# A change to a kernel

A Trainium2 kernel in raw Bass. Each change is traced through the code before it is run; then its result is given, and at the end why.

## The inputs

From the reference program:

~~~python
D_MODEL = 1024
BATCH = 1
SEQ = 256
DEPTH = 2
GRID_W = 64
CTX_LEN = 256
N_EVEN = (DEPTH + 1) // 2
N_ODD = DEPTH // 2
D_FF = 4 * D_MODEL
N_MOD = 6
EPS = 1e-6
F32 = jnp.float32
MLA_HEADS = 8
MLA_NOPE = 64
MLA_ROPE = 32
MLA_V = 64
MLA_QK = MLA_NOPE + MLA_ROPE
MLA_Q_RANK = 3 * D_MODEL // 8
MLA_KV_RANK = D_MODEL // 4
ROPE_THETA = 10000.0
Q_BLOCK = 128
GLA_HEADS = 4
GLA_DK = 64
GLA_DV = 128
GLA_GATE_RANK = 16
GLA_GATE_NORM = 16.0
GLA_CHUNK = 64
GDN_HEADS = 8
GDN_DK = 64
GDN_DV = 128
GDN_CONV = 3
GDN_CHUNK = 64
EVEN_SPLITS = (MLA_Q_RANK, MLA_KV_RANK, MLA_ROPE,
               GLA_HEADS * GLA_DK, GLA_HEADS * GLA_DK, GLA_HEADS * GLA_DV, GLA_HEADS * GLA_DV,
               2 * GLA_GATE_RANK)
EVEN_IN = 2240
MIX_WIDTH = MLA_HEADS * MLA_V + GLA_HEADS * GLA_DV
GDN_QKV = 2 * GDN_HEADS * GDN_DK + GDN_HEADS * GDN_DV
ODD_SPLITS = (GDN_QKV, GDN_HEADS * GDN_DV, 2 * GDN_HEADS, 2 * GDN_HEADS)
ODD_IN = 3104
GDN_WIDTH = GDN_HEADS * GDN_DV
HEAD_DIM = 64
def setup_inputs(seed=0):
    out = dict(first_inputs(seed))
    for name, value in second_inputs(seed + 1).items():
        if name != "x":
            out[name + "_2"] = value
    return out
def setup_inputs(seed=0):
    import zlib
    import numpy as np
    out = dict(_drawn_inputs(seed))
    spreads = {}
    factors = {'mla_q_norm': 8.0,
     'mla_kv_norm': 6.1,
     'gla_gate_bias': 5.291,
     'gla_o_norm': 4.798,
     'gdn_o_norm': 3.016,
     'mem_norm_2': 4.318,
     'b_gate_r_2': 42.192,
     'b_gate_i_2': 8.0,
     'sinks_2': 11.147,
     'norm_kv_2': 8.0}
    for name, (base, spread) in spreads.items():
        noise = np.random.default_rng([zlib.crc32(name.encode()), seed]).standard_normal(out[name].shape)
        drawn = base * np.exp(spread * noise) if base else spread * noise
        out[name] = jnp.asarray(drawn.astype(out[name].dtype))
    for name, factor in factors.items():
        out[name] = (out[name] * factor).astype(out[name].dtype)
    return out
~~~

## The kernel

This version passes the check below. Parts that the changes do not touch are left out, as marked.

~~~python
import numpy as np
import concourse.bass as bass
from concourse import mybir
from contextlib import ExitStack
F32 = mybir.dt.float32
F32R = mybir.dt.float32r
I32 = mybir.dt.int32
ALU = mybir.AluOpType
ACT = mybir.ActivationFunctionType
AX = mybir.AxisListType
P = 128
D = 1024
# ... lines 13 to 15 left out
T = LAT + CTX
TB = T // P
NMOD = 6
# ... lines 19 to 23 left out
QR, KVR = 3 * D // 8, D // 4
QB, KVB = QR // P, KVR // P
GH, GDK, GDV, GRANK = 4, 64, 128, 16
GFB = GH * GDK // P
C = 64
# ... lines 29 to 62 left out
        self.sem = ctx.enter_context(nc.semaphore(name))
        self.total = 0
    def take(self, n=1):
        base = self.total
# ... lines 67 to 121 left out
VECTORS = [("c", 2 * KB), ("ada_b", 2 * NMOD * KB), ("norm1_w", 2 * KB), ("norm2_w", 2 * KB), ("final_norm", KB),
           ("mla_q_norm", QB), ("mla_kv_norm", KVB), ("gla_o_norm", 1), ("gdn_conv_w", 3 * 16), ("gdn_o_norm", 1),
# ... lines 124 to 143 left out
def two_block_kernel(nc, d, out):
    ctx = ExitStack()
    with ctx:
# ... lines 147 to 159 left out
        mix = sb("mix", [P, KB, T])
        mod = sb("mod", [P, 2, NMOD * KB, 2])
        gain = sb("gain", [P, 2, 2, KB, 2])
        rstd = sb("rstd", [P, T])
        tmp = sb("tmp", [P, 2, T])
        with nc.sbuf_tensor("arena", [P, ARENA], F32) as arena:
# ... lines 166 to 179 left out
        def vector(name):
            at, n = VCOL[name]
            return vec[:, at:at + n]
# ... lines 183 to 202 left out
        block_done = sig("block_done")
        evac_act, evac_dve = sig("evac_act"), sig("evac_dve")
        sq_act, sq_dve = sig("squares_act"), sig("squares_dve")
        sums_done, root_done, rstd_done = sig("sums_done"), sig("root_done"), sig("rstd_done")
# ... lines 207 to 245 left out
            def wait(self, pe, t, body=None):
                g = self.first + t
                pe.wait_ge(lo_done[g % AHEAD].sem, after(g // AHEAD + 1, body, 1 / AHEAD))
# ... lines 249 to 295 left out
        def product(pe, dst, lhs, rhs, nk, start=True, stop=True, before=None):
            for k in range(nk):
                if before is not None:
                    before(k)
                last = pe.matmul(dst, lhs(k), rhs(k), start=start and k == 0, stop=stop and k == nk - 1)
            return last
        def split_product(pe, dst, lhs, rhs, nk, start=True, stop=True, before=None):
            for k in range(nk):
                if before is not None:
                    before(k)
                pe.matmul(dst, lhs[0](k), rhs[0](k), start=start and k == 0, stop=False)
                pe.matmul(dst, lhs[0](k), rhs[1](k), start=False, stop=False)
                last = pe.matmul(dst, lhs[1](k), rhs[0](k), start=False, stop=stop and k == nk - 1)
            return last
        def split_products(pe, dsts, lhss, rhs, nk, ready, blocks=None, first=0, end=None):
            end = nk - 1 if end is None else end
            for k in range(nk) if blocks is None else blocks:
                ready(k)
                last = [split_product(pe, dst, tuple((lambda _, x=x: x(k)) for x in lhs), tuple((lambda _, x=x: x(k)) for x in rhs),
                                      1, start=k == first, stop=k == end) for dst, lhs in zip(dsts, lhss)]
            return last
        still = ident.rearrange("p (o c) -> p o c", o=1).broadcast_to((P, 2, P))
        def keep_busy(pe, b, n):
            for _ in range(n):
                pe.matmul(bank[b][:, 0:2 * P].rearrange("p (o c) -> p o c", o=2), ident, still, start=True, stop=True)
# ... lines 321 to 338 left out
        class Norm:
            def __init__(self, src, sq, nk, width, features):
                self.src, self.sq, self.nk, self.w, self.n = src, sq, nk, width, features
                self.take()
                self.sum, self.root, self.rstd = sums_done.take(), root_done.take(), rstd_done.take()
            def take(self):
                self.sa, self.sd = sq_act.take((self.nk + 1) // 2), sq_dve.take(self.nk // 2)
            def act_squares(self, act, ready=None):
                for k in range(0, self.nk, 2):
                    if ready is not None:
                        ready(act, k)
                    nc.scalar.activation(self.sq(k), self.src(k), ACT.Square).then_inc(sq_act.sem, 1)
            def dve_squares(self, dve, ready=None):
                for k in range(1, self.nk, 2):
                    if ready is not None:
                        ready(dve, k)
                    nc.vector.tensor_tensor(self.sq(k), self.src(k), self.src(k), ALU.mult).then_inc(sq_dve.sem, 1)
            def pe_sums(self, pe):
                for k in range(self.nk):
                    if k % 2 == 0:
                        pe.wait_ge(sq_act.sem, self.sa + k // 2 + 1)
                    else:
                        pe.wait_ge(sq_dve.sem, self.sd + k // 2 + 1)
                    last = pe.matmul(BSUM[:, 0:self.w], ones, self.sq(k), start=k == 0, stop=k == self.nk - 1)
                last.then_inc(sums_done.sem, 1)
            def act_root(self, act, eps=True):
                act.wait_ge(sums_done.sem, self.sum + 1)
                nc.scalar.activation(rstd[:, 0:self.w], BSUM[:, 0:self.w], ACT.Ln, scale=1.0 / self.n,
                                     bias=eps_col if eps else 0.0).then_inc(root_done.sem, 1)
                act.wait_ge(root_done.sem, self.root + 1)
                nc.scalar.activation(rstd[:, 0:self.w], rstd[:, 0:self.w], ACT.Exp, scale=-0.5)\
                    .then_inc(rstd_done.sem, 1)
            def wait(self, eng):
                eng.wait_ge(rstd_done.sem, self.rstd + 1)
        class Running(Norm):
            def take(self):
                self.sa, self.added = sq_act.take(self.nk), squares_added.take(self.nk - 2)
            def act_square(self, act, n, src):
                nc.scalar.activation(self.sq(n), src, ACT.Square).then_inc(sq_act.sem, 1)
# ... lines 378 to 383 left out
            def pe_sums(self, pe, more=None):
                if more is not None:
                    pe.matmul(BSUM[:, 0:self.w], ones, more, start=True, stop=False)
                pe.wait_ge(squares_added.sem, self.added + self.nk - 2)
                pe.matmul(BSUM[:, 0:self.w], ones, self.sq(0), start=more is None, stop=False)
                pe.wait_ge(sq_act.sem, self.sa + self.nk)
                pe.matmul(BSUM[:, 0:self.w], ones, self.sq(self.nk - 1), start=False, stop=True).then_inc(sums_done.sem, 1)
        def block_of(x, n, s):
            return x[:, bass.ds(n, 1), s].rearrange("p o t -> p (o t)")
        def root_table():
            nc.scalar.preload_act_table_set("natural_log_exp_and_others")
# ... lines 395 to 397 left out
        class Modulated:
            def __init__(self, layer, which, width, kind):
                self.l, self.which, self.w = layer, which, width
# ... lines 401 to 404 left out
            def halves(self, k):
                for z in range(self.parts):
                    yield slice(z * LAT, (z + 1) * LAT), z, mod[:, self.l, 3 * self.which * KB + k, z:z + 1]
            def dve(self, dve, between=None):
                dve.wait_ge(gains_done.sem, 2 * self.l + self.which + 1)
                self.norm.wait(dve)
                for k in range(KB + 1):
                    if between is not None and k == FIRST:
                        between()
                    if k < KB:
                        for s, z, shift in self.halves(k):
                            ins = nc.vector.scalar_tensor_tensor(
                                out=a[:, k, s], in0=h[:, k, s], scalar=gain[:, self.l, self.which, k, z:z + 1],
                                in1=rstd[:, s], op0=ALU.mult, op1=ALU.mult)
# ... lines 419 to 438 left out
        ADA_A = 2 * KB
# ... lines 440 to 445 left out
        ada_a_tiles = ada_tiles(0, 0, ADA_A)
# ... lines 447 to 492 left out
        EARLY = NMOD * KB - ADA_A
        LATE = NMOD * KB
        PER_BODY = 3
        mod_here = [sig(f"modulation_here{s}") for s in range(PER_BODY)]
        mod_used = sig("modulation_used")
        def conditions(x):
            return x[:, 0:4, :].rearrange("p (z k) t -> p z (k t)", z=2)
        def early_w(e):
            s = e % 2
            return two_blocks(a, 4 + 2 * s)
        def late_w(s):
            if s < 2:
                return two_blocks(mix, 4 + 2 * s)
            return tab[:, TURN_AT:TURN_AT + D]
        assert TURN_AT + D <= NTAB
        def two_blocks(x, k):
            return x[:, k:k + 2, :].rearrange("p k t -> p (k t)")
        def dve_features(dve, w, x, to, unread):
            for z in range(2):
                ins = nc.vector.scalar_tensor_tensor(out=(unread, w)[z], in0=w, scalar=1.0, in1=conditions(x)[:, z, :],
                                                     op0=ALU.mult, op1=ALU.mult, accum_out=to(z))
            ins.then_inc(mod_used.sem, 1)
        def dve_early(dve, e):
            if e == 0:
                dve.wait_ge(silu_done.sem, 2)
# ... lines 518 to 524 stand in the diff
                dve.wait_ge(mod_here[s].sem, EARLY_HERE[s] + 16 * (first + body + 1))
            else:
                dve.wait_ge(mod_here[s].sem, after(EARLY_HERE[s] + 16 * (first + 1), loop, 16 / loop[1]))
            n = EARLY + PER_BODY * first + s
            dve.wait_ge(mod_used.sem, n + PER_BODY * body if loop is None else after(n, loop, PER_BODY / loop[1]))
            unread = two_blocks(a, 2) if first < LATE // PER_BODY - 4 else tmp[:, :, :].rearrange("p u t -> p (u t)")
            dve_features(dve, late_w(s), mix, lambda z: mod[:, 1, bass.ds(body * PER_BODY + (first * PER_BODY + s), 1), z:z + 1]
                         .rearrange("p o z -> p (o z)"), unread)
        def sp_conditions(sp, x, n):
            sp.dma_start(x[:, 0:4, :].rearrange("p k t -> p (k t)"), d["cond"].broadcast_to((P, 2 * D)))\
                .then_inc(mod_here[2].sem, 16)
# ... lines 536 to 539 left out
        def sp_early(sp, e):
            if e >= 2:
                sp.wait_ge(mod_used.sem, e - 1)
            sp.dma_start(early_w(e), d["ada_t"][e]).then_inc(mod_here[e % 2].sem, 16)
        def sp_late(sp, body, first, s, loop):
            n = EARLY + PER_BODY * (first - 1) + s + 1
            if loop is None:
                sp.wait_ge(mod_used.sem, n + PER_BODY * body)
            else:
                sp.wait_ge(mod_used.sem, after(n, loop, PER_BODY / loop[1]))
            at = bass.ds(body * PER_BODY + (EARLY + first * PER_BODY + s), 1)
            sp.dma_start(late_w(s), d["ada_t"][at].rearrange("o p k -> (o p) k")).then_inc(mod_here[s].sem, 16)
        def dve_ada(dve, turned, layer, j0, n):
            if turned is None:
                dve.wait_ge(mod_used.sem, EARLY if layer == 0 else EARLY + LATE)
                src = mod[:, layer, j0:j0 + n, :]
            else:
                dve.wait_ge(ada_turned.sem, turned)
                src = ada_columns(layer, j0, n).rearrange("p (j z) -> p j z", z=2)
            bias = vector("ada_b").rearrange("p (l j) -> p l j", l=2)[:, layer, j0:j0 + n]
            link(dve, nc.vector.tensor_tensor(
                mod[:, layer, j0:j0 + n, :], src, bias.rearrange("p (j o) -> p j o", o=1).broadcast_to((P, n, 2)), ALU.add))
            for which, name in ((0, "norm1_w"), (1, "norm2_w")):
                j = (3 * which + 1) * KB
                if not j0 <= j < j0 + n:
                    continue
                w = vector(name).rearrange("p (l k o) -> p l k o", l=2, o=1)[:, layer].broadcast_to((P, KB, 2))
                nc.vector.scalar_tensor_tensor(out=gain[:, layer, which], in0=mod[:, layer, j:j + KB, :], scalar=1.0,
                                               in1=w, op0=ALU.add, op1=ALU.mult).then_inc(gains_done.sem, 1)
        ada_a = Ada(ada_a_tiles, 0, 0, ADA_A, (6, 7))
        n1 = Modulated(0, 0, T, Norm)
        def pe_begin(pe):
            for t in range(2 * KB):
                if t == KB:
                    pe.wait_ge(loaded.sem, 16 * SMALL)
                    n1.norm.pe_sums(pe)
# ... lines 576 to 580 left out
        cq, ckv, kpe = cv(QB, T), cv(KVB, T), cv(T)
# ... lines 582 to 587 left out
        even_tiles = Tiles(18, lambda t: tile_at(w_even, t))
        glow_tiles = Tiles(2, lambda t: tile_at(d["even_glow"], t, GRANK), KB, GRANK)
        even_blocks = [(i, 0, P, (cq, i) if i < QB else (ckv, i - QB)) for i in range(5)] + [(5, 64, ROPE, (kpe, None))]
# ... lines 591 to 593 left out
        even_lin = Linear(evac_act, len(even_blocks), 4)
        def even_sync(n):
# ... lines 596 to 599 left out
            return t, even_tiles.done(t, units - 1 if last else b), units - b if last else 1, last
        def pe_even_in(pe):
            for n in range(FIRST):
                even_tiles.wait(pe, n)
                even_lin.free(pe, n)
            for ins in split_products(pe, [even_lin.bank(n)[:, :] for n in range(FIRST)], [even_tiles.parts(n) for n in range(FIRST)],
                                      split_x(T), KB, lambda k: n1.ready(pe, k)):
                ins.then_inc(block_done.sem, UNITS)
            for n, (t, c0, m, (dst, i)) in enumerate(even_blocks):
# ... lines 609 to 611 left out
                if even_blocks[n - 1][0] != t:
                    even_tiles.wait(pe, t)
                    if dst is gv:
                        even_tiles.wait(pe, t + 1)
                even_lin.free(pe, n)
                o = even_lin.bank(n)
                if dst is gv:
                    ins = split_product(pe, o[:, 0:256].rearrange("p (b c) -> p b c", b=2), split_x(P, i * P),
                                        even_tiles.two(t), KB)
                else:
# ... lines 622 to 627 stand in the diff
                act.wait_ge(block_done.sem, done)
                o = even_lin.bank(n)
                func = ACT.Copy
                if dst is gv:
                    part = (t - 10) // 2
                    o, to = o[:, 0:256], gv[:, i, part * 256:(part + 1) * 256]
                elif dst is kpe:
                    o, to = o[64:64 + ROPE, :], kpe[64:64 + ROPE, :]
                elif dst is glow:
                    if i == 0:
                        act.wait_ge(pool_filled.sem, 1)
                    o, to = o[0:m, :], glow[0:m, i, :]
                else:
# ... lines 641 to 657 stand in the diff
        ranked = sig("ranked")
        cqn, ckvn = mix[:, 0:QB, :], mix[:, QB:QB + KVB, :]
        swing = cv(2 * T)
        norm_q = Norm(lambda k: cq[:, k, :], lambda k: mix[:, QB + KVB + k, :], QB, T, QR)
        norm_kv = Norm(lambda k: ckv[:, k, :], lambda k: swing[:, k * T:(k + 1) * T], KVB, T, KVR)
        w_uq, w_ukv = cv(QB, MH * MQK), cv(KVB, MH * (NOPE + MV))
        mla_here, mla_mm = sig("mla_weights_here"), sig("mla_mm")
        assert cv.at <= 2 * HIDDEN
        cv.at = 2 * HIDDEN
        qT, kT = cv(MH, T), cv(MH, T)
        vt = arena[:, 0:TB * MH * MV].rearrange("p (b f) -> p b f", b=TB)
        mla_end = cv.at
        NPAIRS, NQUADS = MH // 2, MH // 4
        q_lin = Linear(evac_act, NPAIRS + NQUADS)
        kv_lin = Linear(evac_act, NPAIRS + TB)
        rope_mm, rope_done = sig("rope_mm"), sig("rope_done")
# ... lines 674 to 692 stand in the diff
            pe.wait_ge(mla_here.sem, 32)
            for n in range(NQUADS + NPAIRS):
                if n == 0:
                    pe.wait_ge(ranked.sem, QB)
# ... lines 697 to 704 stand in the diff
                product(pe, kv_lin.bank(n)[:, :], lambda k: w_ukv[:, k, n * P:(n + 1) * P], lambda k: ckvn[:, k, :], KVB)\
                    .then_inc(mla_mm.sem, 1)
            heads = [w_ukv[:, k, MH * NOPE:] for k in range(KVB)]
            for tb in range(TB):
                kv_lin.free(pe, NPAIRS + tb)
                product(pe, kv_lin.bank(NPAIRS + tb)[:, :], lambda k: ckvn[:, k, tb * P:(tb + 1) * P], lambda k: heads[k], KVB)\
                    .then_inc(mla_mm.sem, 1)
            for g in range(4):
                if g == 0:
                    pe.wait_ge(evac_act.sem, q_lin.base + NPAIRS + NQUADS)
# ... lines 715 to 720 left out
        def act_mla_project(act):
            for n in range(NQUADS + NPAIRS):
# ... lines 723 to 732 left out
                ins.then_inc(evac_act.sem, 1)
            for n in range(NPAIRS + TB):
# ... lines 735 to 741 left out
                ins.then_inc(evac_act.sem, 1)
# ... lines 743 to 764 left out
        class Attention:
# ... lines 766 to 771 left out
            def wait(self, eng, s, u):
                if u >= 0:
                    eng.wait_ge(s.sem, self.b[s.sem] + u + 1)
# ... lines 775 to 790 left out
            def pe(self, pe, ready):
                n = len(self.units)
                for i in range(n + 4):
# ... lines 794 to 801 left out
                    if i == 2:
                        keep_busy(pe, 1, 5)
# ... lines 804 to 849 left out
        for q0, k0, kn in ((0, 0, T), (LAT, LAT, CTX)):
            for first in range(0, MH, 2):
                for q in range(q0, q0 + LAT, P):
                    for par in range(2):
                        hd = first + par
                        mla_units.append(dict(q=qT[0:MQK, hd, q:q + P], k=kT[0:MQK, hd, k0:k0 + kn],
                                              v=[vt[:, b, hd * MV:(hd + 1) * MV] for b in range(k0 // P, (k0 + kn) // P)],
                                              rows=slice(par * MV, (par + 1) * MV), out=mix[:, first // 2, q:q + P]))
        mla = Attention(mla_units, room)
        def pe_mla(pe):
            def ready(pe, i):
# ... lines 861 to 864 left out
                if i == 0:
                    pe.wait_ge(evac_act.sem, kv_lin.base + NPAIRS + TB)
# ... lines 867 to 869 left out
        def act_mla(act):
            act.wait_ge(mod_used.sem, EARLY)
# ... lines 872 to 883 left out
        ktok = mix[:, 4:4 + 2 * GFB, :].rearrange("p q (t f) -> p q t f", t=TB)
# ... lines 885 to 898 left out
        def pe_gla(pe):
# ... lines 900 to 948 left out
            for f in range(GH // 2):
# ... lines 950 to 956 left out
                if f == 0:
                    keep_busy(pe, 4, 9)
# ... lines 959 to 971 left out
        def act_gla(act):
# ... lines 973 to 981 left out
            for q in range(2 * GFB):
# ... lines 983 to 986 left out
                nc.scalar.activation(tmp[:, q % 2, :], bank[q][:, :], ACT.Exp, scale=-1.0 / 16).then_inc(G["decays"], 1)
# ... lines 988 to 1005 left out
        def dve_gla(dve):
# ... lines 1007 to 1010 left out
            for q in range(2 * GFB):
# ... lines 1012 to 1015 left out
                link(dve, nc.vector.tensor_tensor(kinv[:, q, :], gk[:, f, :], tmp[:, q % 2, :], ALU.mult))
# ... lines 1017 to 1020 left out
            for q in range(2 * GFB):
                z = q // GFB
                for hh in range(2):
# ... lines 1024 to 1026 left out
                    src = bank[6 + hh][:, :].rearrange("p (t i) -> p t i", t=TB)
                    if z == 0:
                        nc.vector.tensor_tensor(ascore[:, hd], src, mask, ALU.mult).then_inc(G["masked"], 1)
                    else:
                        part = tmp[:, hh, :].rearrange("p (t i) -> p t i", t=TB)
                        link(dve, nc.vector.tensor_tensor(part, src, mask, ALU.mult))
# ... lines 1033 to 1052 left out
            for hd in range(GH):
                dve.wait_ge(G["outs"], hd + 1)
                nc.vector.scalar_tensor_tensor(out=mix[:, 4 + hd, :], in0=gout[:, hd, :], scalar=vector("gla_o_norm"),
                                               in1=gg[:, hd, :], op0=ALU.mult, op1=ALU.mult).then_inc(G["gated"], 1)
            for hd in range(GH):
                dve.wait_ge(G["gated"], hd + 1)
                dve.wait_ge(G["roots"], GH + hd + 1)
                nc.vector.tensor_tensor(mix[:, 4 + hd, :], mix[:, 4 + hd, :], groot[:, hd, :], ALU.mult).then_inc(G["merged"], 1)
# ... lines 1061 to 1158 left out
        class Entry(Residual):
# ... lines 1160 to 1172 left out
            def act_roots(self, act):
                act.wait_ge(sums_done.sem, self.norm.sum + 1)
                nc.scalar.activation(rstd[:, 0:LAT], BSUM[:, 0:LAT], ACT.Ln, scale=1.0 / D, bias=eps_col).then_inc(root_done.sem, 1)
                act.wait_ge(root_done.sem, self.norm.root + 1)
                nc.scalar.activation(rstd[:, 0:LAT], rstd[:, 0:LAT], ACT.Exp, scale=-0.5).then_inc(rstd_done.sem, 1)
                act.wait_ge(entry_root.sem, 2)
                nc.scalar.activation(rstd[:, LAT:T], tmp[:, 0, LAT:T], ACT.Ln, scale=1.0 / D).then_inc(entry_root.sem, 1)
                act.wait_ge(entry_root.sem, 3)
                nc.scalar.activation(rstd[:, LAT:T], rstd[:, LAT:T], ACT.Exp, scale=-0.5).then_inc(entry_root.sem, 1)
# ... lines 1182 to 1188 left out
            def dve_sums(self, dve):
                dve.wait_ge(root_done.sem, self.norm.root + 1)
                nc.vector.tensor_scalar(tmp[:, 0, 0:LAT], BSUM[:, 0:LAT], EPS, EPS * EPS * D, ALU.mult, ALU.add).then_inc(entry_root.sem, 1)
                dve.wait_ge(entry_root.sem, 1)
                nc.vector.tensor_tensor(tmp[:, 0, LAT:T], tmp[:, 0, 0:LAT], BSUM[:, LAT:T], ALU.add).then_inc(entry_root.sem, 1)
            def ready(self, pe, k):
                pe.wait_ge(xl_done.sem, self.x_lo + k + 1)
        class Mlp:
# ... lines 1197 to 1224 left out
            def act(self, act, norm):
                for up, down, res, base in self.parts:
                    def empty(i, n, b):
# ... lines 1228 to 1230 left out
                        nc.scalar.activation(tmp[:, u, 0:self.w], up.lin.bank(b)[:, 0:self.w], ACT.Relu).then_inc(relus.sem, 1)
# ... lines 1232 to 1339 left out
        QKT = {2: by_heads(a[:, 4:8, :].rearrange("p k t -> p (k t)"), P), 3: last_QKT}
# ... lines 1341 to 1449 left out
        def act_odd_in(act):
# ... lines 1451 to 1471 left out
            def root(i):
# ... lines 1473 to 1501 left out
            for i in range(VB):
                act.wait_ge(block_done.sem, odd_done(NB_CONV + i))
                nc.scalar.activation(sg[:, i, :], sg_lin.bank(i)[:, 0:LAT], ACT.Copy).then_inc(evac_act.sem, 1)
# ... lines 1505 to 1515 left out
        def dve_odd_in(dve):
# ... lines 1517 to 1539 left out
            def sums():
# ... lines 1541 to 1544 left out
                for cp in range(2):
                    for par in range(2):
                        src = bank[(6, 4)[cp]][half(par), 0:64].rearrange("p (c x) -> p c x", c=TB)
                        src = src.rearrange("p c (z h r) -> p c z h r", z=2, r=2)[:, :, :, :, par]
                        dst = gend[half(par), :, :, :].rearrange("p (c r) z h -> p c r z h", r=2)[:, :, cp]
# ... lines 1550 to 1610 left out
        def pe_gdn_sums(pe, p):
# ... lines 1612 to 1617 left out
            for z, u in units(p):
                if p == 1:
                    pe.wait_ge(evac_act.sem, sg_lin.base + VB)
# ... lines 1621 to 1902 left out
        def dve_gdn_query(dve, p):
            for z, u in units(p):
# ... lines 1905 to 1907 left out
                for par in range(2):
                    for c in range(2):
                        e = DE[p % 2][half(c), z].rearrange("p (h r) c -> p h r c", r=2)[:, :, par, :]
                        dst = QKT[p][half(c), z].rearrange("p (h r) i -> p h r i", r=2)[:, :, par, c * C:(c + 1) * C]
# ... lines 1912 to 1937 left out
        def dve_gdn_out(dve, b):
            h2, par = b // 2, b % 2
            dve.wait_ge(N["o"], b + 1)
            dst = mix[:, :, 0:LAT].rearrange("p (h r) t -> p h r t", r=2)[:, 2 * h2:2 * h2 + 2, par, :]
            nc.vector.tensor_copy(dst, obank(b)[:, :].rearrange("p (h t) -> p h t", h=2)).then_inc(N["oc"], 1)
# ... lines 1943 to 2024 left out
        def pool_gdn(pool):
            pool.wait_ge(loaded.sem, gdn_tables)
            pool.wait_ge(evac_act.sem, sg_lin.base + VB)
# ... lines 2028 to 2181 left out
        class Post:
# ... lines 2183 to 2186 left out
            def act(self, act):
                def empty(i, n, b):
# ... lines 2189 to 2191 left out
                    nc.scalar.activation(block_of(a, n, slice(0, LAT)), o, ACT.Copy).then_inc(evac_act.sem, 1)
# ... lines 2193 to 2201 left out
            def pe_sums(self, pe):
                self.norm.pe_sums(pe, self.more)
            def dve(self, dve, x=None):
                self.proj.walk(dve, split_lo, hold=True)
                dve.wait_ge(evac_act.sem, self.proj.lin.base + KB)
# ... lines 2207 to 2217 left out
        class Blocks:
# ... lines 2219 to 2252 left out
            def dve_scaled(self, dve, n, dst, by):
                dve.wait_ge(block_done.sem, self.done(n))
                nc.vector.tensor_tensor(dst, self.lin.bank(n)[:, 0:LAT], by, ALU.mult).then_inc(evac_dve.sem, 1)
            def act(self, act, n):
# ... lines 2257 to 2259 left out
                dst, func = self.blocks[n] if n < m else (self.tokens[n - m], ACT.Copy)
                nc.scalar.activation(dst, o, func).then_inc(evac_act.sem, 1)
# ... lines 2262 to 2276 left out
        class Grouped:
# ... lines 2278 to 2286 left out
            def wait(self, eng, s, i):
                if i >= 0:
                    eng.wait_ge(s.sem, self.b[s.sem] + i + 1)
# ... lines 2290 to 2341 left out
            def dve(self, dve, between=None, tail=None):
                for i in range(self.n + 3):
                    if i < self.n:
                        g, src = self.groups[i], self.scores(i)
                        self.wait(dve, att_scores, i)
                        self.wait(dve, att_probs, i - 3)
                        if "mask" in g:
# ... lines 2349 to 2352 left out
                            src = self.wide(i)
# ... lines 2354 to 2372 left out
            def act(self, act, tail=None):
                for i in range(self.n + 2):
                    if i < self.n:
                        g = self.groups[i]
                        src, dst = (self.wide(i),) * 2 if "mask" in g else (self.scores(i), self.probs(i))
# ... lines 2378 to 2394 left out
                    nc.gpsimd.tensor_copy(self.wide(i)[:, :, self.groups[i]["nk"]], self.groups[i]["sinks"])\
# ... lines 2396 to 2405 left out
        class Ffn:
# ... lines 2407 to 2423 left out
            def act(self, act, before):
                before.act_next(act, self.pre)
                self.pre.norm.act_root(act)
                def empty(i, n, b):
                    if b % 2 == 0:
                        u = b // 2
                        act.wait_ge(evac_dve.sem, n + (self.up.lin.base + 1))
                        nc.scalar.activation(tmp[:, u, 0:LAT], a[:, 2 + u, 0:LAT], ACT.Silu).then_inc(B["ffn"].sem, 1)
                self.up.walk(act, split_hi, empty, late=True)
                self.post.act(act)
            def dve(self, dve, x=None):
                self.pre.norm.wait(dve)
                nc.vector.tensor_scalar(self.post.more, BSUM[:, 0:LAT], EPS / P, EPS * EPS * D / P, ALU.mult, ALU.add)
                def empty(i, n, b):
                    u = b // 2
                    dve.wait_ge(block_done.sem, self.up.done(n))
                    if b % 2 == 0:
                        nc.vector.tensor_tensor(a[:, 2 + u, 0:LAT], bank[b][:, 0:LAT], rstd[:, 0:LAT], ALU.mult)\
# ... lines 2442 to 2447 left out
                    nc.vector.tensor_tensor(a[:, u, 0:LAT], tmp[:, u, 0:LAT], bank[b][:, 0:LAT], ALU.mult).then_inc(evac_dve.sem, 1)
# ... lines 2449 to 2454 left out
        out_x = [Operand(lambda k: mix[:, k, 0:LAT], KB, slice(0, LAT))]
        out_a = Projection(lambda n, r: dyn(d["w_out_2"][0], n), whole(), KB, LAT, split_x(LAT), evac_act, banks=4, first=4)
# ... lines 2457 to 2466 left out
        for qb, size in ((1, 2), (0, 3)):
            nk = (qb + 1) * P
            for first in range(0, SQH // 2, size):
                for par in range(2):
# ... lines 2471 to 2476 left out
                    swa_groups.append(dict(heads=members, nk=nk, rows=half(par), mask=window[:, 2 * P - nk:2 * P],
                                           sinks=nsink[:, 2 * first + par:2 * (first + size):2],
                                           out=mix[half(par), first:first + size, qb * P:(qb + 1) * P]))
        att_b = Grouped(memory_groups(1) + swa_groups, HD ** -0.5)
        out_x.append(Operand(lambda k: mix[:, k, 0:LAT], KB, slice(0, LAT), [6, 7, 0, 1, 2, 3, 4, 5]))
        out_b = Projection(lambda n, r: dyn(d["w_out_2"][1], n), whole(), KB, LAT, split_x(LAT), evac_act, banks=4, first=4)
# ... lines 2483 to 2510 left out
        def pe_second(pe):
            def entry_ready(pe, k):
                if k == 3:
                    entry.norm.pe_sums(pe)
                entry.ready(pe, k)
            def beside(n):
                if n == 4:
                    pe.wait_ge(entered.sem, 1)
                    mem_norm.pe_sums(pe)
                if n == 7:
                    keep_busy(pe, 7, 4)
# ... lines 2522 to 2543 left out
            post_a.pe_sums(pe)
            keep_busy(pe, 6, 6)
            ffn_a.pe(pe)
            keep_busy(pe, 6, 6)
            def kv_root(n):
                if n == 2:
                    pre_kv.norm.pe_sums(pe)
                else:
                    keep_busy(pe, 6, 4)
                    pre_kv.norm.wait(pe)
                    for b in range(2):
                        ins = pe.matmul(BROOT[:, 2 * b:2 * b + 2], rstd[:, b * P:(b + 1) * P], ident[:, 0:2], start=True, stop=True)
# ... lines 2556 to 2562 left out
            keep_busy(pe, 6, 5)
# ... lines 2564 to 2574 left out
            post_b.pe_sums(pe)
            keep_busy(pe, 6, 6)
            ffn_b.pe(pe)
        def act_second(act):
            mem_norm.act_squares(act, lambda e, k: e.wait_ge(B["mem"].sem, 32))
            cw = vector("conv_w_2").rearrange("p (t n) -> p t n", t=4)
            for n in range(LB):
# ... lines 2582 to 2585 left out
                if n == 3:
                    act.wait_ge(entered.sem, 1)
                    mem_norm.act_root(act)
# ... lines 2589 to 2609 left out
            for n in range(LB, 2 * LB + 2):
# ... lines 2611 to 2615 left out
                if n == 10:
                    act.wait_ge(B["small"].sem, 4)
                    act.wait_ge(B["gate_out"].sem, 2 * LB)
                    root_table()
# ... lines 2620 to 2630 left out
            root_table()
# ... lines 2632 to 2645 left out
            pre_kv.norm.act_root(act)
# ... lines 2647 to 2666 left out
        def dve_second(dve):
            mem_norm.dve_squares(dve, lambda e, k: e.wait_ge(B["mem"].sem, 32))
            cw = vector("conv_w_2").rearrange("p (t n) -> p t n", t=4)
            dve.wait_ge(entry_root.sem, 4)
            for n in range(LB + 1):
                if n < LB:
                    in_a.dve_scaled(dve, n, gr[:, n, :], rstd[:, LAT:T])
# ... lines 2674 to 2692 left out
            for k in range(KB):
                in_a.dve_scaled(dve, LB + k, gelu[:, k, :] if k < LB else mq[:, k - LB, :], rstd[:, LAT:T])
                nc.vector.scalar_tensor_tensor(out=memn[k], in0=mem[k], scalar=vector("mem_norm_2")[:, k:k + 1],
                                               in1=rstd[:, 0:LAT], op0=ALU.mult, op1=ALU.mult).then_inc(B["memn"].sem, 1)
# ... lines 2697 to 2703 left out
            def recurrence(step):
# ... lines 2705 to 2720 left out
                if step == 6:
                    dve.wait_ge(B["gelu"].sem, 1)
                    nc.vector.tensor_tensor(mix[:, 0:LB, 0:LAT], gr[:, :, :], gelu[:, :, :], ALU.mult).then_inc(B["lr_s"].sem, 1)
# ... lines 2724 to 2741 left out
            for n in range(4):
                if n < 2:
                    kv_sh.dve_scaled(dve, n, shk[:, n, :], rstd[:, 0:LAT])
# ... lines 2745 to 2752 left out
            for t in range(in_b.tiles.n):
# ... lines 2754 to 2756 left out
                in_b.dve_scaled(dve, t, qs[:, t, :] if t < 6 else mq[:, t - 6, :], rstd[:, 0:LAT])
# ... lines 2758 to 2772 left out
        def sp_tiles(sp, g):
            def load(t, source, loop=None):
                at = g.ring_first + t
                dst = g.landing(t)
                if g.body is not None:
                    dst = dst[:, 0:g.rows[t % len(g.rows)][1], :]
# ... lines 2779 to 2787 left out
                sp.dma_start(dst, source).then_inc(here[at % RAW].sem, 16)
            if g.body is None:
                for t in range(g.n):
# ... lines 2791 to 2793 left out
                    if g is even_tiles and t == AHEAD + FIRST:
# ... lines 2795 to 2798 left out
                    if g is odd_tiles and t == VB + QKB:
                        sp.wait_ge(mod_used.sem, EARLY + LATE)
                        sp.dma_start(turn(1), d["tab1"]).then_inc(loaded.sem, 16)
                    load(t, g.source(t))
                    nth = t + (even_tiles.n if g is glow_tiles else 0)
                    if g is even_tiles and t == AHEAD + FIRST:
                        sp_early(sp, 2)
                        sp_early(sp, 3)
                    elif g in (even_tiles, glow_tiles) and nth > AHEAD + FIRST:
                        sp_early(sp, nth - 4)
                if g is glow_tiles:
                    for e in range(even_tiles.n + glow_tiles.n - 4, EARLY):
                        sp_early(sp, e)
            else:
                begin = int(held_by(g.ring_first - 1)[0].unsplit)
                side = late_bodies.get(g)
                if side == 0:
                    begin = 1
                    sp.wait_ge(xl_done.sem, even_x.base_lo + KB)
                    sp_conditions(sp, mix, 1)
# ... lines 2819 to 2839 left out
        def _(sp):
            sp.dma_start(vec[:, :], d["vec"]).then_inc(silu_inputs.sem, 16)
            for group in Tiles.every:
                if group is glow_tiles:
# ... lines 2844 to 2861 left out
            pool_second(pool)
        @block.scalar
        def _(act):
            act_silu_c(act)
            root_table()
            n1.norm.act_squares(act, arrived)
            ada_a.act_copy(act, 0)
            n1.norm.act_root(act)
            ada_a.act_copy(act, 1)
            n1.act(act, lambda: [split_hi(act, g) for g in range(FIRST)])
            split_hi(act, FIRST)
# ... lines 2873 to 2882 stand in the diff
            act_rest0(act)
            act_layer1(act)
            act_second(act)
        @block.vector
        def _(dve):
            dve_clear_c(dve)
            n1.norm.dve_squares(dve, arrived)
            dve_ada(dve, ada_a.turned(), 0, 0, ADA_A)
# ... lines 2891 to 2900 stand in the diff
            dve_rest0(dve)
            dve_layer1(dve)
            dve_second(dve)
        @block.tensor
        def _(pe):
# ... lines 2906 to 2915 stand in the diff
            pe_rest0(pe)
            pe_layer1(pe)
            pe_second(pe)
SMALL = 2
WEIGHTS = {"mlp_w1": P, "mlp_w2": P, "even_w_in": P, "mla_w_uq": MH * MQK, "mla_w_ukv": MH * (NOPE + MV),
           "even_w_out": P, "gdn_w_in": P, "gdn_w_out": P, "w_mem_kv_2": P, "w_in_a_2": P, "w_kv_shared_2": P, "w_in_b_2": P,
           "w_out_2": P, "w_ffn_in_2": P, "w_ffn_out_2": P}
PLAIN = ["w_gate_r_2", "w_gate_i_2"]
EVEN_COLS = [P * i for i in range(5)] + [E_KPE - 64] + [E_GQ + P * i for i in range(12)]
def in_tiles(w, cols, starts=None):
# ... lines 2926 to 2995 left out
~~~

## The check

Each version is built for the chip and then run in the instruction-level simulator with its race detector on. The run must end, and the outputs must be finite and agree with the reference within bounds. A version can fail by a data race, a semaphore race, a deadlock, NaN or inf, wrong values, a read of memory that it has not written, or a refusal by the build. The simulator fills memory that was never written with NaN and refuses most reads of bytes that still belong to an earlier tile.

## Change 1, to the kernel above

~~~diff
--- before.py
+++ after.py
@@ -518,7 +518,8 @@
             dve.wait_ge(mod_here[e % 2].sem, 16 * (e // 2 + 1))
             if e > 0:
                 dve.wait_ge(mod_used.sem, e)
-            dve_features(dve, early_w(e), a, lambda z: mod[:, 0, ADA_A + e, z:z + 1], two_blocks(mix, 0 if e < SECOND else 6))
+            unread = tmp[:, :, :].rearrange("p u t -> p (u t)")
+            dve_features(dve, early_w(e), a, lambda z: mod[:, 0, ADA_A + e, z:z + 1], unread)
         EARLY_HERE = (16 * (EARLY // 2), 16 * (EARLY // 2), 32)
         def dve_late(dve, body, first, s, loop):
             if loop is None:
@@ -622,6 +623,11 @@
                     w = glow_tiles.stationary(i) if dst is glow else even_tiles.parts(t)
                     ins = split_product(pe, o[:, :], w, split_x(T), KB)
                 ins.then_inc(block_done.sem, inc)
+                if n == SUMS_Q:
+                    norm_q.pe_sums(pe)
+                if n == SUMS_KV:
+                    norm_kv.pe_sums(pe)
+        SUMS_Q, SUMS_KV = 9, 16
         def act_even_in(act):
             for n, (t, c0, m, (dst, i)) in enumerate(even_blocks):
                 t, done, inc, last = even_sync(n)
@@ -641,17 +647,31 @@
                     o, to = o[:, :], dst[:, i, :]
                     func = ACT.Silu if dst is gg else ACT.Copy
                 nc.scalar.activation(to, o, func).then_inc(evac_act.sem, 1)
+                if n == 5:
+                    root_table()
+                    norm_q.act_squares(act)
+                if n == SUMS_Q + 1:
+                    norm_q.act_root(act)
+                    norm_kv.act_squares(act)
+                if n == SUMS_KV + 1:
+                    norm_kv.act_root(act)
                 if last:
                     for b in range(2 if dst is gv else 1):
                         if even_tiles.first + t + b + AHEAD < even_end:
                             split_hi(act, even_tiles.first + t + b + AHEAD)
         even_end = glow_tiles.first + glow_tiles.n
-        SECOND = even_tiles.n + glow_tiles.n + 4
         def dve_even_in(dve):
             dve_early(dve, 0)
             dve_early(dve, 1)
             for t in range(AHEAD, even_tiles.n + glow_tiles.n):
                 split_lo(dve, even_tiles.first + t)
+                if t == 10:
+                    norm_q.dve_squares(dve, lambda e, k: e.wait_ge(evac_act.sem, even_lin.base + 5))
+                if t == 14:
+                    dve_ranks(dve, 0)
+                    norm_kv.dve_squares(dve)
+                if t == 18:
+                    dve_ranks(dve, 1)
                 dve_early(dve, t - 2)
         def pool_glow_ones(pool):
             nc.gpsimd.memset(glow[0:GRANK + 1, :, :], 1.0).then_inc(pool_filled.sem, 1)
@@ -674,19 +694,12 @@
         rope_cos = table("mla_rope")[64:96, 0:LAT]
         rope_sin = table("mla_rope")[64:96, LAT:2 * LAT]
         rope_rot = table("mla_rope")[64:96, 2 * LAT:2 * LAT + ROPE]
-        def dve_ranks(dve):
-            r = 0
-            dve.wait_ge(mod_used.sem, SECOND)
-            for norm, src, dst, nk, name in ((norm_q, cq, cqn, QB, "mla_q_norm"), (norm_kv, ckv, ckvn, KVB, "mla_kv_norm")):
-                norm.wait(dve)
-                for k in range(nk):
-                    nc.vector.scalar_tensor_tensor(out=dst[:, k, :], in0=src[:, k, :], scalar=vector(name)[:, k:k + 1],
-                                                   in1=rstd[:, :], op0=ALU.mult, op1=ALU.mult).then_inc(ranked.sem, 1)
-                if norm is norm_q:
-                    norm_kv.dve_squares(dve)
-            for e in range(SECOND, EARLY):
-                dve_early(dve, e)
-            dve_ada(dve, None, 0, ADA_A, EARLY)
+        def dve_ranks(dve, which):
+            norm, src, dst, nk, name = ((norm_q, cq, cqn, QB, "mla_q_norm"), (norm_kv, ckv, ckvn, KVB, "mla_kv_norm"))[which]
+            norm.wait(dve)
+            for k in range(nk):
+                nc.vector.scalar_tensor_tensor(out=dst[:, k, :], in0=src[:, k, :], scalar=vector(name)[:, k:k + 1],
+                                               in1=rstd[:, :], op0=ALU.mult, op1=ALU.mult).then_inc(ranked.sem, 1)
         def pe_mla_project(pe):
             pe.wait_ge(evac_act.sem, even_lin.base + 6)
             pe.matmul(rope_bank(4), rope_rot, kpe[64:96, 0:LAT], start=True, stop=True).then_inc(rope_mm.sem, 1)
@@ -697,8 +710,6 @@
                 q_lin.free(pe, n)
                 product(pe, q_lin.bank(n)[:, :], lambda k: w_uq[:, k, n * P:(n + 1) * P], lambda k: cqn[:, k, :], QB)\
                     .then_inc(mla_mm.sem, 1)
-                if n == 0:
-                    pe.wait_ge(root_done.sem, norm_kv.root + 1)
             pe.wait_ge(ranked.sem, QB + KVB)
             for n in range(NPAIRS):
                 kv_lin.free(pe, n)
@@ -2873,10 +2884,6 @@
             act_conditions(act, a, 0)
             act_even_in(act)
             root_table()
-            norm_q.act_squares(act)
-            norm_q.act_root(act)
-            norm_kv.act_squares(act)
-            norm_kv.act_root(act)
             act_mla_project(act)
             act_mla(act)
             act_gla(act)
@@ -2891,10 +2898,9 @@
             n1.dve(dve, lambda: [split_lo(dve, g) for g in range(FIRST)])
             split_lo(dve, FIRST)
             dve_even_in(dve)
-            norm_q.dve_squares(dve, lambda e, k: e.wait_ge(evac_act.sem, even_lin.base + 5))
-            for e in range(even_tiles.n + glow_tiles.n - 2, SECOND):
+            for e in range(even_tiles.n + glow_tiles.n - 2, EARLY):
                 dve_early(dve, e)
-            dve_ranks(dve)
+            dve_ada(dve, None, 0, ADA_A, EARLY)
             dve_rope(dve)
             dve_mla(dve)
             dve_gla(dve)
@@ -2906,10 +2912,6 @@
             pe_begin(pe)
             keep_busy(pe, 7, 15)
             pe_even_in(pe)
-            keep_busy(pe, 7, 5)
-            norm_q.pe_sums(pe)
-            keep_busy(pe, 7, 2)
-            norm_kv.pe_sums(pe)
             pe_mla_project(pe)
             pe_mla(pe)
             pe_gla(pe)
~~~

### Trace

1. The hunks in order.
- `dve_early`: the discarded output `unread` moves from `two_blocks(mix, 0 or 6)` to all of `tmp`.
- `pe_even_in`: `norm_q.pe_sums` after block 9, `norm_kv.pe_sums` after block 16; touches `BSUM`, `sq_act`, `sq_dve`, `sums_done`.
- `act_even_in`: `root_table()` and q squares after block 5; q root and kv squares after block 10; kv root after block 17; touches `cq`, `ckv`, `mix[:, 5:8]`, `swing`, `rstd`.
- `dve_even_in`: `SECOND` removed; q square at t = 10; `dve_ranks(0)` and kv square at t = 14; `dve_ranks(1)` at t = 18.
- `dve_ranks`: one norm per call; the wait `mod_used >= SECOND` goes.
- `pe_mla_project`: the wait on `root_done` goes.
- Engine bodies: the old calls go, with two `keep_busy`; the remaining `dve_early` calls run up to `EARLY`, then `dve_ada`.

2. Numbers. KB = 8, T = 512, QB = 3, KVB = 2, EARLY = 48 − 16 = 32. Tiles 0–4 give cq and ckv, tile 5 kpe, tiles 6–9 gq and gk. `part = (t - 10) // 2` puts gv on tiles 10–13, 2 parts × TB = 4, so 8 blocks, n = 10..17. gg is then n = 18..21 on tiles 14–17, and glow n = 22, 23. The list itself (lines 591 to 593) is left out, but n = 9, 10, 16, 17 all exist on this count.

3. Is `tmp` a legal dump? It holds 2 × 512 = 1024 elements per partition, the same as `early_w(e)`. It is only written here. Successive `dve_features` calls are separated by `dve.wait_ge(mod_used.sem, e)`. Within one call z = 0 writes `tmp` and z = 1 writes `w`. `dve_late` already builds this same view. No printed line uses `tmp` on another engine before `act_gla`, which follows `act.wait_ge(mod_used.sem, EARLY)` in `act_mla`. With the dump gone from `mix`, the wait on `SECOND` has nothing left to protect.

4. Are `cq` and `ckv` written before the squares read them? ACT writes them at n = 0..4, each with an `evac_act` increment. `norm_q.act_squares(act)` has no `ready`, so it reads `cq[:, 0]` and `cq[:, 2]` after the copy of n = 5 with no wait of its own. Between them ACT waits on `block_done` for later blocks. With `Linear(..., 4)`, `even_lin.free(pe, n)` presumably holds block n until copy n − 4 is done. That would order block 5 after copy 1 only, and not after copy 2, the writer of `cq[:, 2]`. `free` is left out, and so is `split_hi`, which stands in between and may hold waits. In the old order the wait for block 23 covered all of this. Is the read of `cq[:, 2]` ordered after its write at n = 2? No printed line orders it by semaphore. Copies 3, 4, 5, a table load and the first square lie between them on a FIFO queue. The Trainium skill, "VectorE: DVE Perf Modes", treats a same-engine read-after-write as needing a semaphore, and its measured stale reads were between consecutive instructions. This stays open as a possible race. The DVE square waits `evac_act >= even_lin.base + 5`, which covers `cq[:, 1]` and `ckv[:, 1]`. The kv square on ACT comes after the wait for block 10, hence after copy 6.

5. Is `rstd` still in use when `norm_q.act_root` overwrites it? The n1 readers on DVE come before the `n1.ready(pe, k)` waits, which come before block 0, so they are done by block 10. The second overwrite, `norm_kv.act_root`, waits on `sums_done` from the kv sums. Those wait `sq_dve` for the DVE kv square, which is issued after the `dve_ranks(0)` reads of `rstd`. This chain is unchanged from the old `dve_ranks`. The `dve_ranks(1)` reads wait `rstd_done` through `norm.wait`.

6. Is `BSUM` overwritten while ACT reads it? The kv sums wait `sq_act >= sa + 1`. The kv square on ACT follows `act.wait_ge(root_done.sem, root + 1)` of the q root, so the Ln read of the q sums is complete. The bank of `BSUM` is defined in lines left out. `even_lin` is built with 4, and `ada_a` uses banks (6, 7), so nothing printed puts `BSUM` on a rotating bank.

7. Is there a cycle of waits? A tile t + AHEAD is split on ACT after the last block of tile t. AHEAD is not printed.
- DVE at t = 10 needs copy 4, which needs only tiles 0–4.
- PE after block 9 needs that DVE square, so `split_lo(10)`. In a ring of AHEAD slots that needs PE done with tile 10 − AHEAD ≤ 9, which holds.
- DVE at t = 14 runs `split_lo(14)`, then waits for the q root. The root follows copy 10 and needs tile 10 and 11, both split on DVE earlier.
- `split_lo(14)` needs tile 14 − AHEAD released. With AHEAD = 4 that is tile 10, released at block 13, or block 16 at the latest if the parts alternate. Either comes before the kv sums, which follow block 16.
- DVE at t = 18 needs the kv root after copy 17, on tiles up to 13. `split_lo(18)` needs tile 14 released if AHEAD = 4, at block 18, after the kv sums, which need only DVE's t = 14 work.
- PE later waits for glow tile 19, split after `dve_ranks(1)`, which is satisfied by then.
- `sp_early(nth - 4)` waits `mod_used >= nth - 5`, reached at DVE step nth − 4, which needs only earlier tile loads. Tiles 11–13 do not depend on the stall at t = 14.
No cycle appears for AHEAD ≥ 4. For AHEAD of 2, `split_lo(14)` could need a tile released only after block 16.

8. Is `swing` free earlier? It comes from `cv(2 * T)`, taken after the even destinations and before `cv.at` is reset, so the printed lines give it its own bytes. Where the raw tiles land is left out. `mix[:, 0:8]` is written for the first time here, as the early conditions and weights sit in `a`.

9. The removed wait `root_done >= norm_kv.root + 1` held the matmuls after the first q product behind the Ln read of the kv sums. Now that wait is gone; the first product waits `mla_here >= 32`, `ranked >= QB` and `q_lin.free(pe, n)`, as before. However, glow block 23 waits `lo_done` for tile 19, which DVE issues after `norm.wait` for the kv `rstd_done`. That orders every later matmul after the Ln. The rope matmul into `rope_bank(4)` also follows block 23. The removed `keep_busy` calls carried no waits. The removed `pe_sums` used to order PE after the last ACT copies. The first wait in `pe_mla_project` is only `evac_act >= base + 6`. `q_lin.free(pe, n)` presumably covers banks 0–3, since `q_lin` counts on the same semaphore, but its body is left out.

10. Tables and counts. The squares from n = 5 on and the copies at n = 6..17 run under the log/exp set, and Silu begins at n = 18, after the kv root. The Trainium skill, "ScalarE: Activation LUTs", says the compiler inserts a load where one is needed. The order of increments on `sq_act`, `sq_dve`, `sums_done` and `root_done` is still n1, q, kv, which matches the `take` order; on `ranked` it is q, then kv.

11. Weighing. No fault is certain on the printed lines. The possible ones, in the order met, are the unwaited ACT read of `cq[:, 2]` at n = 5, a deadlock if AHEAD is small, and bank reuse in `pe_mla_project`. The first is the nearest and is closed by no printed semaphore. In the old order it was covered transitively, and now `block_done` for block 5 reaches back at most to copy 1. The forecast is a data race on `cq`, with a pass as the close alternative.

Verdict before the run: it fails with a data race (chance of passing: 45 in 100).

### Result

The version failed with a data race.

~~~text
RaceCondition: Single-core race (core 0)
READ(arena) without proper synchronization with prior op WRITE(arena) which is Activation instruction #35, but this READ is only synchronized with Activation instructions through #34.
Prior Instruction I-1627 : ACT Activation wait:S[block_done]>=36 out=[dt.float32@arena_set+1024:[[24576, 128], [1, 512]]] in=[dt.float32@bank2_set:[[512, 128], [1, 512]], 0, 1, 0] func=ActivationFunctionType.Copy  update:S[evac_act]++1
Current Instruction I-1645 : ACT Activation out=[dt.float32@mix_set+3584:[[4096, 128], [1, 512]]] in=[dt.float32@arena_set+1024:[[24576, 128], [1, 512]], 0, 1, 0] func=ActivationFunctionType.Square  update:S[squares_act]++1
~~~

## Trying a fix

Step 4 found this. WRITE `#35` (I-1627) is copy n = 2 from `bank2` into `cq[:, 2]`; READ I-1645 is the q square into `mix[:, 7]` (+3584), synchronized only through `#34`, copy n = 1. The repair supplies an ACT wait on `evac_act` before the squares.

~~~diff
--- before.py
+++ after.py
@@ -650,4 +650,5 @@
                 if n == 5:
                     root_table()
+                    act.wait_ge(evac_act.sem, even_lin.base + 6)
                     norm_q.act_squares(act)
                 if n == SUMS_Q + 1:
~~~

At n = 5 ACT has issued exactly six copies, so `even_lin.base + 6` is reachable without another engine, adds no cycle, and leaves every later increment behind the wait. It covers all of `cq` and also `ckv[:, 0]` for the kv square. The main risk is a second fault hidden so far: bank reuse at `q_lin.free`, or a deadlock if AHEAD is small. A pass is more likely than not. Chance of passing: 77 in 100.

The patched version passed the check.

The run confirms the cause in the simulator; the patched version was not run on a chip. The patch cures the fault. For the q squares `base + 3` would do, so `base + 6` gives up their possible overlap with the end of copies 3 to 5; copy 3 is the one that the kv square needs. "`#34`, copy n = 1" guesses at left-out lines: the `split_hi` call follows copy 1. That the kv square needs a wait of its own was not tested.

## Why change 1 failed

Off TensorE, queue order on one engine does not order a compute instruction's read after an earlier compute instruction's write. The Trainium skill, "VectorE: DVE Perf Modes", agrees. Before the change the squares stood after `act_even_in`, where the waits for the last blocks likely covered them. Harm on a chip is unsettled: the skill's stale reads were between consecutive instructions, and here three copies, three `split_hi` calls, a table load and a square intervene.

The trace in hindsight. Step 4 decided it and holds: it named the unwaited ACT read of `cq[:, 2]` and its write. Its reach of `block_done` back to copy 1 was a guess about the left-out `free`, and the message shows only that the reach stops just short of copy 2. Steps 2, 6, 7, 8 and 9 also rested on left-out lines: the block list, the bank of `BSUM`, AHEAD, the tile landing and `q_lin.free`. The patched version keeps the moved sums and ranks and leaves out the `root_done` wait as the change does, so the deadlock and bank-reuse doubts did not arise in the simulator.

To carry over. When a call is moved earlier into a loop of the same engine, check that each buffer it reads has a semaphore wait, direct or through another engine, that reaches the last instruction writing it, or, where the same engine wrote it, an explicit drain in between. A wait that covered it at the old position may reach only a few blocks back at the new one.
